# A change to a kernel

A Trainium2 kernel in Tile. Each change is traced through the code before it is run; then its result is given, and at the end why.

## The inputs

From the reference program:

~~~python
D_MODEL = 1024
BATCH = 1
SEQ = 2048
DEPTH = 1
DEC_BATCH = 8
DEC_SEQ = 8
PAST_LEN = 16384
PAGE_SIZE = 128
D_MIX = 2 * D_MODEL
W_POOL = D_MIX // 2
W_LRU = D_MIX - W_POOL
POOL_WINDOWS = (2, 4, 8, 16)
N_POOL_GROUPS = 4
POOL_GROUP = W_POOL // N_POOL_GROUPS
POOL_BUF = 15
LRU_HEADS = 8
LRU_HEAD_DIM = W_LRU // LRU_HEADS
CONV_WIDTH = 4
CONV_BUF = CONV_WIDTH - 1
LRU_C = 8.0
NORM_EPS = 1e-6
D_IN = 2 * W_POOL + 2 * W_LRU
kernel_name = "hymba_pool_rglru_decoder_step"
_drawn_inputs = setup_inputs
def setup_inputs(seed: int = 0) -> dict:
    key = jax.random.key(seed)
    ks = jax.random.split(key, 20)
    f32 = jnp.float32
    a0 = jax.random.uniform(ks[15], (DEPTH, W_LRU), f32, 0.9, 0.999)
    a_base = a0 ** (1.0 / LRU_C)
    return {
        "x_prompt": jax.random.normal(ks[0], (BATCH, SEQ, D_MODEL), f32),
        "x_sample": jax.random.normal(ks[1], (DEC_BATCH, DEC_SEQ, D_MODEL), f32),
        "state_pool": jax.random.normal(ks[2], (DEPTH, DEC_BATCH, POOL_BUF, W_POOL), f32),
        "state_conv": jax.random.normal(ks[3], (DEPTH, DEC_BATCH, CONV_BUF, W_LRU), f32),
        "state_lru": 0.5 * jax.random.normal(ks[4], (DEPTH, DEC_BATCH, W_LRU), f32),
        "norm_pre": 1.0 + 0.1 * jax.random.normal(ks[5], (DEPTH, D_MODEL), f32),
        "norm_post": 1.0 + 0.1 * jax.random.normal(ks[6], (DEPTH, D_MODEL), f32),
        "w_in": jax.random.normal(ks[7], (DEPTH, D_MODEL, D_IN), f32) * D_MODEL ** -0.5,
        "pool_w": jax.random.normal(ks[8], (DEPTH, N_POOL_GROUPS, POOL_GROUP, POOL_GROUP), f32) * POOL_GROUP ** -0.5,
        "pool_scale": 1.0 + 0.1 * jax.random.normal(ks[9], (DEPTH, W_POOL), f32),
        "conv_w": jax.random.normal(ks[10], (DEPTH, CONV_WIDTH, W_LRU), f32) * CONV_WIDTH ** -0.5,
        "conv_b": 0.02 * jax.random.normal(ks[11], (DEPTH, W_LRU), f32),
        "lru_wa": jax.random.normal(ks[12], (DEPTH, LRU_HEADS, LRU_HEAD_DIM, LRU_HEAD_DIM), f32) * LRU_HEAD_DIM ** -0.5,
        "lru_ba": 0.02 * jax.random.normal(ks[13], (DEPTH, W_LRU), f32),
        "lru_wx": jax.random.normal(ks[14], (DEPTH, LRU_HEADS, LRU_HEAD_DIM, LRU_HEAD_DIM), f32) * LRU_HEAD_DIM ** -0.5,
        "lru_bx": 0.02 * jax.random.normal(ks[16], (DEPTH, W_LRU), f32),
        "lru_lam": jnp.log(a_base) - jnp.log1p(-a_base),
        "w_out": jax.random.normal(ks[17], (DEPTH, D_MIX, D_MODEL), f32) * D_MIX ** -0.5,
    }
def setup_inputs(seed=0):
    import zlib
    import numpy as np
    out = dict(_drawn_inputs(seed))
    spreads = {}
    factors = {'lru_ba': 8.0, 'lru_bx': 7.673}
    for name, (base, spread) in spreads.items():
        noise = np.random.default_rng([zlib.crc32(name.encode()), seed]).standard_normal(out[name].shape)
        drawn = base * np.exp(spread * noise) if base else spread * noise
        out[name] = __import__('jax').numpy.asarray(drawn.astype(out[name].dtype))
    for name, factor in factors.items():
        out[name] = (out[name] * factor).astype(out[name].dtype)
    return out
~~~

## The kernel

This version passes the check below. Parts that the changes do not touch are left out, as marked.

~~~python
import math
from contextlib import ExitStack
import numpy as np
import concourse.bass as bass
import concourse.tile as tile
from concourse import mybir
from concourse._compat import with_exitstack
F32 = mybir.dt.float32
F32R = mybir.dt.float32r
I32 = mybir.dt.int32
AF = mybir.ActivationFunctionType
ALU = mybir.AluOpType
P = 128
D = 1024
KT = D // P
T_P = 2048
N_S, S_S = 8, 8
T_ALL = T_P + N_S * S_S
CW = 426
CHUNKS = [(s, min(s + CW, T_ALL)) for s in range(0, T_ALL, CW)]
NCH = len(CHUNKS)
LAST = NCH - 1
XO = 16
XR = [(s - (XO if e == T_ALL else 0), e) for s, e in CHUNKS]
assert all(b - a <= CW for a, b in XR)
PW = T_P - CHUNKS[LAST][0]
PB = 15
CB = 3
SP_ST = PB + S_S
SC_ST = CB + S_S
W_LRU_LAST = PW + N_S * SC_ST
TW = max(PB + CW, W_LRU_LAST, 512)
EW = max(PB + CW, PB + PW + N_S * SP_ST, 512)
NG = 4
WINDOWS = (2, 4, 8, 16)
NH = 8
NBLK = 16
EPS = 1e-6
LOG2E = 1.4426950408889634
LN2_HI = 0.693359375
LN2_LO = -2.12194440e-4
ROUND = 12582912.0
PIECE = 512
C_SCALE, C_CW, C_CB, C_BA, C_BX, C_LAM, C_NP = 0, 8, 40, 48, 56, 64, 72
N_PAR = 80
WIN_LATE = (3,)
T3, T1, T2, T4 = range(4)
# ... lines 48 to 54 stand in the diff
N_FILL = 2
R_AT = 7
N_TT = (T_ALL + P - 1) // P
@with_exitstack
def hymba_kernel(
    ctx: ExitStack,
    tc: tile.TileContext,
# ... lines 62 to 67 stand in the diff
    w_out: bass.AP,
    par: bass.AP,
    norm_post: bass.AP,
    st_pool: bass.AP,
    st_conv: bass.AP,
    st_lru: bass.AP,
    y: bass.AP,
    o_pool: bass.AP,
    o_conv: bass.AP,
    o_lru: bass.AP,
):
    nc = tc.nc
    sb = ctx.enter_context(tc.tile_pool(name="sb", bufs=1))
    ps = ctx.enter_context(tc.tile_pool(name="ps", bufs=4, space=bass.MemoryType.PSUM))
    def t_tile(name, dtype=F32):
        return sb.tile([P, TW], dtype, tag="t", bufs=T_BUFS, name=name)
    def e_tile(name):
        return sb.tile([P, EW], F32, tag="e", bufs=E_BUFS, name=name)
    def raw_tile(name):
        return sb.tile([P, 512], F32, tag="raw", bufs=RAW_BUFS, name=name)
    def half_tile(name, dtype=F32R):
        return sb.tile([P, 2, 4 * P], dtype, tag="whl", bufs=8, name=name)
    def z_psum(name):
        return ps.tile([P, 512], F32, tag="z", bufs=4, name=name)
    def s_psum(name):
        return ps.tile([P, 512], F32, tag="s", bufs=4, name=name)
    def split(hi, lo, src, hi_eng, lo_eng):
        if hi_eng is nc.scalar:
            hi_eng.copy(out=hi, in_=src)
        else:
            hi_eng.tensor_copy(out=hi, in_=src)
        lo_eng.tensor_tensor(out=lo, in0=src, in1=hi.bitcast(F32), op=ALU.subtract)
    nc.scalar.preload_act_table_set("natural_log_exp_and_others")
    parT = sb.tile([P, N_PAR], F32, name="parT")
    def col(base, i):
        return parT[:, base + i:base + i + 1]
    ones = sb.tile([P, P], F32, name="ones")
    nc.vector.memset(ones, 1.0)
    epsT = sb.tile([P, 2], F32, name="epsT")
# ... lines 107 to 116 stand in the diff
    lam4 = sb.tile([P, NH], F32, name="lam4")
    def softplus4():
        lam = parT[:, C_LAM:C_LAM + NH]
        V = nc.vector
        s8 = sb.tile([P, 6, NH], F32, name="s8")
        n8 = sb.tile([P, NH], I32, name="n8")
        z, n, r, q, e, m = (s8[:, i, :] for i in range(6))
        V.tensor_scalar(out=m, in0=lam, scalar1=-1.0, scalar2=0.0, op0=ALU.mult, op1=ALU.max)
        V.scalar_tensor_tensor(out=z, in0=lam, scalar=-1.0, in1=lam, op0=ALU.mult, op1=ALU.max)
        V.tensor_scalar(out=n, in0=z, scalar1=LOG2E, scalar2=126.0, op0=ALU.mult, op1=ALU.min)
        V.tensor_scalar(out=n, in0=n, scalar1=ROUND, scalar2=-ROUND, op0=ALU.add, op1=ALU.add)
        V.scalar_tensor_tensor(out=r, in0=n, scalar=LN2_HI, in1=z, op0=ALU.mult, op1=ALU.subtract)
        V.scalar_tensor_tensor(out=r, in0=n, scalar=LN2_LO, in1=r, op0=ALU.mult, op1=ALU.add)
        V.tensor_scalar(out=r, in0=r, scalar1=-1.0, scalar2=None, op0=ALU.max)
        V.tensor_scalar(out=q, in0=r, scalar1=1.0 / math.factorial(8), scalar2=None, op0=ALU.mult)
        for i in range(7, 0, -1):
            V.scalar_tensor_tensor(out=q, in0=q, scalar=1.0 / math.factorial(i), in1=r, op0=ALU.add, op1=ALU.mult)
        V.tensor_scalar(out=n, in0=n, scalar1=-1.0, scalar2=127.0, op0=ALU.mult, op1=ALU.add)
        V.tensor_copy(out=n8, in_=n)
        V.tensor_scalar(out=n8, in0=n8, scalar1=23, scalar2=None, op0=ALU.logical_shift_left)
        V.scalar_tensor_tensor(out=e, in0=q, scalar=1.0, in1=n8.bitcast(F32), op0=ALU.add, op1=ALU.mult)
        V.tensor_scalar(out=q, in0=e, scalar1=2.0, scalar2=None, op0=ALU.add)
        V.reciprocal(out=q, in_=q)
        V.tensor_tensor(out=e, in0=e, in1=q, op=ALU.mult)
        V.tensor_tensor(out=r, in0=e, in1=e, op=ALU.mult)
        V.tensor_scalar(out=q, in0=r, scalar1=1.0 / 15, scalar2=None, op0=ALU.mult)
        for i in range(6, 0, -1):
            V.scalar_tensor_tensor(out=q, in0=q, scalar=1.0 / (2 * i + 1), in1=r, op0=ALU.add, op1=ALU.mult)
        V.scalar_tensor_tensor(out=q, in0=q, scalar=1.0, in1=e, op0=ALU.add, op1=ALU.mult)
        V.scalar_tensor_tensor(out=q, in0=q, scalar=2.0, in1=m, op0=ALU.mult, op1=ALU.add)
        V.tensor_scalar(out=lam4, in0=q, scalar1=4.0, scalar2=None, op0=ALU.mult)
    mixed = tc.dram_tile([P, NBLK, T_ALL], F32, name="mixed")
    def load_w(blk):
        t = []
        for h in range(2):
            r = raw_tile(f"wr{blk}_{h}")
            nc.sync.dma_start(out=r, in_=w_in[blk, :, 512 * h:512 * (h + 1)])
            t.append(half_tile(f"w{blk}_{h}"))
            split(t[h][:, 0, :], t[h][:, 1, :], r, nc.scalar, nc.gpsimd)
        return t
    def load_small(src, n, name):
        r = raw_tile(name + "r")
        nc.sync.dma_start(out=r[:, :n], in_=src)
        return split_small(r, n, name)
    def split_small(r, n, name):
        t = sb.tile([P, 2, 512], F32R, tag="sw", bufs=1, name=name)
        split(t[:, 0, :n], t[:, 1, :n], r[:, :n], nc.scalar, nc.gpsimd)
        return t
    wtd = tc.dram_tile([P, 4, KT, PIECE], F32, name="wtd")
    s2d = tc.dram_tile([P, N_PAIR, 2, PIECE], F32, name="s2d")
    def tp_tile(name):
        return sb.tile([P, 512], F32, tag="tp", bufs=4, name=name)
    def half_slot(name, dtype):
        return sb.tile([P, KT * CW], dtype, tag="xn", bufs=2 * NCH, name=name)
    xn = [None] * NCH
    xraw = [None] * NCH
    def load_x(c, k0, k1):
        lo, hi = XR[c]
        W = hi - lo
        if xraw[c] is None:
            xraw[c] = half_slot(f"xr{c}", F32)
        dst = xraw[c][:, k0 * W:k1 * W].rearrange("p (k t) -> p k t", t=W)
        return nc.sync.dma_start(out=dst, in_=xt[:, k0:k1, lo:hi])
    def x_part(c, k):
        lo, hi = XR[c]
        W = hi - lo
        if xraw[c] is not None:
            return xraw[c][:, k * W:(k + 1) * W]
        t = raw_tile(f"x{c}_{k}")[:, :W]
        nc.sync.dma_start(out=t, in_=xt[:, k, lo:hi])
# ... lines 187 to 192 stand in the diff
        t = tok_box[i] = slot[:hi - lo, pos * D:(pos + 1) * D]
        nc.sync.dma_start(out=t, in_=x[lo:hi, :])
    def tok_square(i):
        t = tok_box[i]
        nc.scalar.activation(out=t, in_=t, func=AF.Square, accum_out=tok[:t.shape[0], 0, i:i + 1])
    def tok_rsqrt(i0, i1):
        V = nc.vector
        ms, u, r = (tok[:, i, i0:i1] for i in range(3))
        V.tensor_scalar(out=ms, in0=ms, scalar1=1.0 / D, scalar2=EPS, op0=ALU.mult, op1=ALU.add)
        nc.scalar.activation(out=r, in_=ms, func=AF.Ln)
        nc.scalar.activation(out=r, in_=r, func=AF.Exp, scale=-0.5)
# ... lines 204 to 227 stand in the diff
        if xn[c] is None:
            xn[c] = half_slot(f"xh{c}", F32R), half_slot(f"xl{c}", F32R)
        los = []
        def lo():
            if los:
                p, src = los.pop(0)
                lo_part(c, p, src, lo_engs[p.start // W * len(lo_engs) // KT])
        for k in range(KT):
            src = x_part(c, k)
            last = nc.vector.scalar_tensor_tensor(
                out=src, in0=src, scalar=col(C_NP, k), in1=r, op0=ALU.mult, op1=ALU.mult)
            n = 1 if xraw[c] is None or (c == 1 and k < 2) else 2
            if n == 1 or k % 2:
                k0 = k + 1 - n
                if n == 2:
                    src = xraw[c][:, k0 * W:(k + 1) * W]
                p = slice(k0 * W, (k + 1) * W)
                nc.scalar.copy(out=xn[c][0][:, p], in_=src)
                lo()
                los.append((p, src))
# ... lines 248 to 254 stand in the diff
        eng.tensor_tensor(out=xn[c][1][:, p], in0=src, in1=xn[c][0][:, p].bitcast(F32), op=ALU.subtract)
    def w_k(w, k):
        if len(w) == 2:
            return (w[k // 4][:, i, (k % 4) * P:(k % 4 + 1) * P] for i in range(2))
        o = k % 2 * 256 + w[4] * P
        return (w[k // 2][:, i, o:o + P] for i in range(2))
    def z_k(out, w, c, k, ext=False):
        W = XR[c][1] - XR[c][0]
        o = 0 if ext or c < LAST else XO
        wh, wl = w_k(w, k)
        xh, xl = (xn[c][i][:, k * W + o:(k + 1) * W] for i in range(2))
        nc.tensor.matmul(out, lhsT=wh, rhs=xh, start=(k == 0), stop=False)
        nc.tensor.matmul(out, lhsT=wh, rhs=xl, start=False, stop=False)
        nc.tensor.matmul(out, lhsT=wl, rhs=xh, start=False, stop=(k == KT - 1))
    def z_matmul(w, c, name, ext=False):
        lo, hi = XR[c] if ext else CHUNKS[c]
        out = z_psum(name)[:, :hi - lo]
        for k in range(KT):
            z_k(out, w, c, k, ext)
        return out
    def mm3(out, terms):
        n = len(terms)
        for i, (wh, wl, ah, al) in enumerate(terms):
# ... lines 278 to 282 left out
    def hist_tile(name):
        return sb.tile([P, 16], F32, tag="hist", bufs=4, name=name)
    def pool_evac(blk, j, c, Z, hist, rs):
        E = e_tile(f"e{blk}_{c}")
        W = CHUNKS[c][1] - CHUNKS[c][0]
        if c == 0:
            nc.gpsimd.memset(E[:, 0:PB], 0.0)
        elif hist is not None:
            nc.gpsimd.tensor_copy(out=E[:, 0:PB], in_=hist[:, :PB])
        if rs is not None:
            nc.vector.tensor_tensor(out=E[:, PB:PB + W], in0=Z, in1=rs, op=ALU.mult)
        elif c < LAST:
            nc.scalar.copy(out=E[:, PB:PB + W], in_=Z)
        else:
            if hist is None:
                nc.scalar.copy(out=E[:, 0:PB + PW], in_=Z[:, XO - PB:XO + PW])
                Z = Z[:, XO:]
            else:
                nc.scalar.copy(out=E[:, PB:PB + PW], in_=Z[:, :PW])
            nc.scalar.copy(
                out=seq8(E, PB + PW, SP_ST, PB, S_S),
                in_=Z[:, PW:].rearrange("p (s t) -> p s t", t=S_S),
            )
            sp = sb.tile([P, N_S, PB], F32, tag="sp", bufs=2, name=f"sp{blk}")
# ... lines 307 to 313 left out
    def pool_window(blk, g, c, E):
# ... lines 315 to 318 left out
        while sh < w:
            dst = (t_tile if g == 0 and c < LAST else e_tile)(f"s{blk}_{c}_{sh}")
            last = 2 * sh == w
            first = PB if last else 2 * sh - 1
# ... lines 323 to 328 left out
        W = CHUNKS[c][1] - CHUNKS[c][0]
        if c < LAST:
            nc.vector.scalar_tensor_tensor(
                out=d[:, :W], in0=S[:, PB:PB + W], scalar=1.0 / w, in1=E[:, PB:PB + W],
                op0=ALU.mult, op1=ALU.subtract)
        else:
            nc.vector.scalar_tensor_tensor(
                out=d[:, :PW], in0=S[:, PB:PB + PW], scalar=1.0 / w, in1=E[:, PB:PB + PW],
                op0=ALU.mult, op1=ALU.subtract)
            nc.vector.scalar_tensor_tensor(
                out=d[:, PW:W].rearrange("p (s t) -> p s t", t=S_S),
                in0=seq8(S, PB + PW, SP_ST, PB, S_S), scalar=1.0 / w,
                in1=seq8(E, PB + PW, SP_ST, PB, S_S), op0=ALU.mult, op1=ALU.subtract)
            op = sb.tile([P, N_S + 1, PB], F32, tag="op", bufs=1, name=f"op{blk}")
# ... lines 343 to 345 left out
        if c == 0:
            f = t_tile(f"df{blk}")
            nc.vector.tensor_tensor(out=f[:, :w - 1], in0=S[:, PB:PB + w - 1], in1=rcnt[:, :w - 1], op=ALU.mult)
            nc.vector.tensor_tensor(out=d[:, :w - 1], in0=f[:, :w - 1], in1=E[:, PB:PB + w - 1], op=ALU.subtract)
# ... lines 350 to 356 left out
    def pool_mm(g, c, ds, sgs, pw):
        Ys = []
        for j in range(2):
            Y = s_psum(f"y{2 * g + j}_{c}")[:, :CHUNKS[c][1] - CHUNKS[c][0]]
            mm3(Y, [
                (pw[:, 0, 256 * k + P * j:256 * k + P * (j + 1)], pw[:, 1, 256 * k + P * j:256 * k + P * (j + 1)],
# ... lines 363 to 366 left out
        lo, hi = CHUNKS[c]
# ... lines 368 to 372 left out
    def load_pw(g):
        return load_small(pool_w[g], 512, f"pw{g}")
    def fold_load(g, q):
        r = raw_tile(f"wt{g}_{q}")
        nc.sync.dma_start(out=r, in_=w_pt[g, q])
        h = sb.tile([P, EW], F32R, tag="e", bufs=E_BUFS, name=f"wth{g}_{q}")[:, :512]
        l = sb.tile([P, 512], F32R, tag="raw", bufs=RAW_BUFS, name=f"wtl{g}_{q}")
        split(h, l, r, nc.scalar, nc.gpsimd)
        return h, l
    def fold_mm(g, q, hr, pw):
        F = s_psum(f"f{g}_{q}")
        for kk in range(2):
            o = [256 * i + P * kk for i in range(2)]
            mm3(F[:, 256 * kk:256 * (kk + 1)], [
                (hr[0][:, o[i]:o[i] + P], hr[1][:, o[i]:o[i] + P],
                 pw[:, 0, 256 * i:256 * (i + 1)], pw[:, 1, 256 * i:256 * (i + 1)]) for i in range(2)])
        t = wA[q]
        split(t[:, 0, :], t[:, 1, :], F, nc.scalar, nc.vector)
    def fold_q(g, q, pw):
        fold_mm(g, q, fold_load(g, q), pw)
    def w_combos():
        for k in range(KT):
            r = {}
            for i, j in ((0, 0), (1, 1), (0, 1), (1, 0)):
                r[i, j] = tp_tile(f"wo{k}_{i}{j}")
                nc.sync.dma_start(
                    out=r[i, j], in_=w_out[(8 * i + k) * P:(8 * i + k + 1) * P, PIECE * j:PIECE * (j + 1)])
            def sub(j, o, a, b):
                nc.vector.tensor_tensor(out=o, in0=a, in1=b, op=ALU.subtract)
# ... lines 402 to 410 left out
    def load_in(t, blk):
        for h in range(2):
            r = raw_tile(f"wr{blk}_{h}")
            nc.sync.dma_start(out=r, in_=w_in[blk, :, 512 * h:512 * (h + 1)])
            split(t[h][:, 0, :], t[h][:, 1, :], r, nc.scalar, nc.gpsimd)
    def pool_direct(g, c, ds, sgs):
        lo, hi = CHUNKS[c]
# ... lines 418 to 422 left out
    def pool_tail(g, c, ds, sgs, pw):
        pool_out(g, c, sgs, pool_mm(g, c, ds, sgs, pw))
    def conv_stage(b, c, U, hist):
        W = CHUNKS[c][1] - CHUNKS[c][0]
        E = e_tile(f"u{b}_{c}")
        n = W if c < LAST else W_LRU_LAST
        if c < LAST:
            nc.scalar.copy(out=E[:, CB:CB + W], in_=U)
        else:
            nc.scalar.copy(out=E[:, CB:CB + PW], in_=U[:, :PW])
            nc.scalar.copy(
# ... lines 434 to 443 left out
        nc.scalar.activation(
            out=xs, in_=U if c < LAST else E[:, CB:CB + n], func=AF.Identity,
            scale=col(C_CW + 8 * CB, b), bias=col(C_CB, b))
# ... lines 447 to 464 left out
    def gate_matmuls(b, c, xh, xl):
        lw = lws[:, :, 256 * (b % 2):256 * (b % 2) + 256]
        n = xh.shape[-1]
        R = s_psum(f"r{b}_{c}")[:, :n]
        I = s_psum(f"i{b}_{c}")[:, :n]
        mm3(R, [(lw[:, 0, 0:P], lw[:, 1, 0:P], xh, xl)])
        mm3(I, [(lw[:, 0, P:2 * P], lw[:, 1, P:2 * P], xh, xl)])
        return R, I
    def lru_gates(b, c, xs, R, I):
        n = xs.shape[-1]
        rv = half_tile(f"rv{b}_{c}", F32)
        r, v = rv[:, 0, :n], rv[:, 1, :n]
        gi = t_tile(f"tg{b}_{c}")[:, :n]
        nc.scalar.activation(out=r, in_=R, func=AF.Sigmoid, bias=col(C_BA, b))
        nc.scalar.activation(out=gi, in_=I, func=AF.Sigmoid, bias=col(C_BX, b))
        nc.scalar.activation(out=r, in_=r, func=AF.Tanh, scale=lam4[:, b:b + 1])
        nc.scalar.activation(out=v, in_=r, func=AF.Identity, bias=ones[:, 0:1])
        nc.gpsimd.tensor_tensor(out=gi, in0=gi, in1=xs, op=ALU.mult)
        return r, gi, v
    def lru_scan(b, c, r, gi, v, prev_h):
# ... lines 485 to 488 left out
        nc.scalar.activation(out=v, in_=v, func=AF.Identity, scale=2.0, bias=neg1)
# ... lines 490 to 494 left out
            out=h, data0=v, data1=gi, initial=0.0 if c == 0 else prev_h, op0=ALU.mult, op1=ALU.add)
        nh = None
        if c < LAST:
            nh = hist_tile(f"hh{b}_{c}")[:, 0:1]
            nc.gpsimd.tensor_copy(out=nh, in_=h[:, CW - 1:CW])
        return h, nh
    def lru_out(b, c, h, sg):
        lo, hi = CHUNKS[c]
        W = hi - lo
        if c < LAST:
            nc.gpsimd.tensor_tensor(out=sg, in0=sg, in1=h, op=ALU.mult)
        else:
            nc.gpsimd.tensor_copy(out=ol[:, b, 0:1], in_=h[:, PW - 1:PW])
            nc.gpsimd.tensor_copy(
                out=ol[:, b, 1:].rearrange("p (s t) -> p s t", t=1), in_=seq8(h, PW, SC_ST, SC_ST - 1, 1))
            nc.gpsimd.tensor_tensor(out=sg[:, :PW], in0=sg[:, :PW], in1=h[:, :PW], op=ALU.mult)
            s3 = sg[:, PW:W].rearrange("p (s t) -> p s t", t=S_S)
            nc.gpsimd.tensor_tensor(out=s3, in0=s3, in1=seq8(h, PW, SC_ST, CB, S_S), op=ALU.mult)
    def lru_store(s):
        b, c = STEPS[s]
# ... lines 515 to 534 stand in the diff
        p = slice(k * CW, (k + 1) * CW)
        V.scalar_tensor_tensor(out=xn[0][1][:, p], in0=x_part(0, k), scalar=col(C_NP, k),
                               in1=xn[0][0][:, p].bitcast(F32), op0=ALU.mult, op1=ALU.subtract)
    xn[0] = half_slot("xh0", F32R), half_slot("xl0", F32R)
    slots = [half_slot(f"tok{i}", F32) for i in range(3)]
    r0 = sb.tile([P, LATE], F32, tag="late", bufs=1, name="r0")[:, :CW]
# ... lines 541 to 625 stand in the diff
            R0 = r_rows(0)
            A.copy(out=r0, in_=R0)
            for j in range(2):
                E, prevE0[j] = pool_evac(j, j, 0, Z0[j], None, r0)
                Es.append(E)
            for j in range(2):
                V.tensor_tensor(out=sgs0[j], in0=Z0[2 + j], in1=r0, op=ALU.mult)
        pend = (0, 0, ds0, sgs0, pw0)
        todo_silu = [(sg, sg) for sg in sgs0]
        prev = prevE0
        LO_ENGS = {2: [V], 3: [V, G, V, G], 4: [V, G]}
        for c in range(1, NCH):
            n = c + 1 if c < LAST else None
            W = CHUNKS[c][1] - CHUNKS[c][0]
            Z = [(s_psum if c == 1 else z_psum)(f"v{j}_{c}")[:, :W] for j in range(2)]
            E, ds, sgs = [None, None], [], []
            def evac(j):
                E[j], prev[j] = pool_evac(j, j, c, Z[j], prev[j], None)
            def gate(j, at=None, then=None, ps_tile=z_psum):
                Zg = ps_tile(f"g{j}_{c}")[:, :W]
# ... lines 646 to 652 stand in the diff
                for sg, Zg in todo_silu:
                    A.activation(out=sg, in_=Zg, func=AF.Silu)
# ... lines 655 to 670 stand in the diff
                Zg.append(gate(1, R2_AT, lambda: r2.append(r_rows(2))))
# ... lines 672 to 700 stand in the diff
            pool_out(0, c - 1, pend[3], Ys)
            if c == LAST:
                Ys = pool_mm(0, c, ds, sgs, pw0)
                pw = load_pw(1)
                hr = [fold_load(1, 0)]
            if c > 1:
# ... lines 707 to 713 stand in the diff
                fold_mm(1, 0, hr[0], pw)
                pool_out(0, c, sgs, Ys)
            pend = (0, c, ds, sgs, pw0)
    for q in range(1, 4):
        fold_q(1, q, pw)
    for j in range(2):
        load_in(wB[2 * j:2 * j + 2], 10 + j)
    combos = w_combos()
    for g in range(1, NG):
        prevE = [None, None]
        for c in range(NCH):
            with tc.issue_after(stores[-1].ins):
                for _ in range(3):
                    next(combos, None)
            W = CHUNKS[c][1] - CHUNKS[c][0]
            ds, sgs = [], []
            def values():
                for j in range(2):
                    blk = 2 * g + j
                    Z = z_matmul(wA[2 * j:2 * j + 2] if c == LAST else wA + [j], c, f"v{blk}_{c}", c == LAST)
                    if c == LAST and g + 1 == NG:
# ... lines 735 to 742 stand in the diff
                        load_in(wB[2 * j:2 * j + 2], blk + 10)
                    sg = t_tile(f"sg{blk}_{c}")[:, :W]
                    nc.scalar.activation(out=sg, in_=Z, func=AF.Silu)
                    sgs.append(sg)
# ... lines 747 to 755 stand in the diff
                values()
                if c == LAST - 1:
                    for j in range(2):
                        load_in(wA[2 * j:2 * j + 2], 2 * g + j)
                gate_blocks()
            if c < LAST:
                pool_direct(g, c, ds, sgs)
            pend = (g, c, ds, sgs, pw)
    wu, wgl = wv
    late = sb.tile([P, LATE], F32, tag="late", bufs=1, name="late")
    stc = late[:, 0:192].rearrange("p (b s t) -> p b s t", b=NH, t=CB)
    stl = late[:, 192:256].rearrange("p (b s) -> p b s", b=NH)
    oc = late[:, 256:472].rearrange("p (b t) -> p b t", b=NH)
    ol = late[:, 472:544].rearrange("p (b t) -> p b t", b=NH)
    with tc.issue_after(stores[-1].ins):
        nc.sync.dma_start(out=stc, in_=st_conv)
        nc.sync.dma_start(out=stl, in_=st_lru)
    with tc.issue_after(last.ins):
        softplus4()
    TILES = [(s, min(s + P, T_ALL)) for s in range(0, T_ALL, P)]
    SHORT = len(TILES) - 1
    def w_job(blk, h, box):
        def load():
            r = raw_tile(f"wr{blk}_{h}")
            nc.sync.dma_start(out=r, in_=w_in[blk, :, 512 * h:512 * (h + 1)])
            return r
        def work(r, lo_eng):
            t = half_tile(f"w{blk}_{h}")
# ... lines 784 to 786 left out
    def gate_w_job(b):
        def load():
            r = raw_tile(f"lw{b}")[:, :256]
            nc.sync.dma_start(out=r, in_=lru_w[b])
# ... lines 791 to 797 left out
    for b in range(NH):
        js = [[], [], [], [], []]
        if b == 0:
            js[0].append(gate_w_job(0))
        if b + 1 < NH:
            js[0].append(gate_w_job(b + 1))
            js[1].append(w_job(17 + b, 0, w_box))
            js[2].append(w_job(17 + b, 1, w_box))
            js[4] += [w_job(25 + b, h, w_box) for h in range(2)]
        for c in range(NCH):
            jobs[b, c] = js[c]
    def run_jobs(js, engs):
        rs = [j[0]() for j in js]
        for i, (j, r) in enumerate(zip(js, rs)):
            j[1](r, engs[i % len(engs)])
    wslots, acc_t = {}, []
    def region(r, k, i):
        p = r * KT + k
        if p // PER_SLOT not in wslots:
            wslots[p // PER_SLOT] = half_slot(f"ws{p // PER_SLOT}", F32R)
# ... lines 818 to 821 left out
    def w_load(j, k):
        n_wld[0] += 1
        r = stage(f"w{j}_{k}", n_wld[0] % 2)
        if j in W_SRC:
            i, h = W_SRC[j]
            src = w_out[(8 * i + k) * P:(8 * i + k + 1) * P, PIECE * h:PIECE * (h + 1)]
# ... lines 828 to 836 left out
    def acc(i):
        while len(acc_t) <= i:
            j = len(acc_t)
            if j < 2 * ACC_SLOT:
                if j % ACC_SLOT == 0:
                    acc_slot[0] = half_slot(f"ac{j}", F32)
# ... lines 843 to 847 left out
    ACC_SLOT = KT * CW // PIECE
    acc_slot = [None]
    def stage(name, e):
        return (raw_tile, tp_tile)[e](name)
    def load_a(i, q, e):
        lo, hi = TILES[i]
# ... lines 854 to 857 left out
    def fg_tile(name, dtype=F32R):
        return sb.tile([P, 2, 512], dtype, tag="fg", bufs=1, name=name)
    def split_a(name, src, lo_eng=None, tile_fn=None):
        t = (tile_fn or half_tile)(name)
        split(t[:, 0, :], t[:, 1, :], src, nc.scalar, lo_eng or nc.vector)
        return t
    def tt(out, a, b, op=ALU.subtract, eng=None):
        (eng or nc.vector).tensor_tensor(out=out, in0=a, in1=b, op=op)
    def product(bank, a, r, start, stop, c0=0, c1=PIECE):
        for k in range(KT):
# ... lines 868 to 872 left out
            nc.tensor.matmul(out, lhsT=al, rhs=wh, start=False, stop=stop and k == KT - 1)
    def product_short(bank, a, r):
        for k in range(KT):
            ah = a[k // 4][:, (k % 4) * P:(k % 4 + 1) * P]
            for i in range(2):
                nc.tensor.matmul(bank, lhsT=ah, rhs=region(r, k, i), start=(k == 0 and i == 0),
                                 stop=(k == KT - 1 and i == 1))
    A = {}
# ... lines 881 to 888 left out
    def prep_11(g, tile_fn=None):
        A["p1", g] = [split_a(f"a11_{g}_{e}", raws["a", g][e], None, tile_fn if e == 0 else None) for e in range(2)]
    def load_s3(g):
        raws["b", g] = [[load_a(2 * g + i, 0, e) for i in range(2)] for e in range(2)]
    def prep_s3(g):
        A["p7", g] = []
        for e in range(2):
            r11, r21 = raws["b", g][e]
            tt(r21, r11, r21)
            A["p7", g].append(split_a(f"s3_{g}_{e}", r21))
    def p1_mm(g):
        bank["a", g] = new_bank(f"p1_{g}")
        product(bank["a", g], A["p1", g], 0, True, True)
    def p1_out(g):
        nc.scalar.copy(out=acc(g), in_=bank["a", g])
# ... lines 904 to 906 left out
    def p7(g):
        b = new_bank(f"p7_{g}")
        product(b, A["p7", g], 1, True, True)
        tt(acc(N_PAIR + g), b, acc(g), ALU.add)
    def short_a(q):
        lo, hi = TILES[SHORT]
# ... lines 913 to 927 left out
    def prep_s2(g):
        A["p6", g] = []
        for e in range(2):
# ... lines 931 to 933 left out
            A["p6", g].append(split_a(f"s2_{g}_{e}", x1))
            nc.sync.dma_start(out=s2d[:, g, e, :], in_=x1)
    def prep_22(g):
        A["p4", g] = [split_a(f"a22_{g}_{e}", rr["z", g][e]) for e in range(2)]
    def prep_s1(g):
        A["p5", g] = [split_a(f"s1_{g}_{e}", rr["y", g][e]) for e in range(2)]
    def p6(g):
        b = new_bank(f"p6_{g}")
        product(b, A["p6", g], 2, True, True)
        tt(acc(2 * N_PAIR + g % 2), b, acc(g), ALU.add)
        tt(acc(N_PAIR + g), b, acc(N_PAIR + g), ALU.add)
    def p4(g):
        b = bank["c", g] = new_bank(f"p4_{g}")
        product(b, A["p4", g], 1, True, True)
        tt(acc(2 * N_PAIR + 2 + g % 2), b, acc(N_PAIR + g), ALU.add)
    def stats(i, n=P):
        return sb.tile([P, 8], F32, tag="st", bufs=3, name=f"st{i}")[:n]
    def load_res(i):
        lo, hi = TILES[i]
# ... lines 953 to 960 left out
    def rsqrt_cols(st, n_sq):
        V = nc.vector
        ms, r, u = st[:, 5:6], st[:, 6:7], st[:, 7:8]
        V.tensor_scalar(out=ms, in0=st[:, 0:1], scalar1=1.0 / D, scalar2=EPS, op0=ALU.mult, op1=ALU.add)
# ... lines 965 to 967 left out
        V.tensor_scalar(out=u, in0=ms, scalar1=-0.5, scalar2=None, op0=ALU.mult)
        V.reciprocal(out=r, in_=r)
        V.tensor_scalar(out=u, in0=u, scalar1=r, scalar2=r, op0=ALU.mult, op1=ALU.mult)
        V.tensor_scalar(out=r, in0=u, scalar1=1.5, scalar2=r, op0=ALU.add, op1=ALU.mult)
        return r
    def finish(i, os, r, xs):
        lo, hi = TILES[i]
# ... lines 975 to 981 left out
    def p5(g):
        b = new_bank(f"p5_{g}")
        product(b, A["p5", g], 0, True, True)
# ... lines 985 to 1001 left out
    def prep_12(g):
        A["p2", g] = [split_a(f"a12_{g}_{e}", rr["w", g][e]) for e in range(2)]
    def prep_s4(g):
        A["p3", g] = []
        for e in range(2):
            s2 = rr["s", g][e]
            tt(s2, rr["w", g][e], s2)
            A["p3", g].append(split_a(f"s4_{g}_{e}", s2))
    R21, R22 = 2, 1
    def p2(g):
        b = bank["d", g] = new_bank(f"p2_{g}")
        product(b, A["p2", g], R21, True, True)
        tt(acc(g), b, acc(g), ALU.add)
    def p3(g):
        b = bank["e", g] = new_bank(f"p3_{g}")
        product(b, A["p3", g], R22, True, True)
# ... lines 1018 to 1025 left out
    def p3_last(g):
        V = nc.vector
        i = 2 * g
        lo, hi = TILES[i]
# ... lines 1030 to 1035 left out
        ys = [raw_tile(f"y{i}_{h}") for h in range(2)]
# ... lines 1037 to 1040 left out
        for h, a in enumerate(halves):
            product(bs[h], A["p3", g], R22, True, True, a.start, a.stop)
        for h, a in enumerate(halves):
# ... lines 1044 to 1054 left out
    def short_1():
# ... lines 1056 to 1058 left out
        nc.scalar.copy(out=S_["fg"][:, 0, :], in_=b)
# ... lines 1060 to 1070 left out
        lo, hi = TILES[SHORT]
# ... lines 1072 to 1084 left out
    held = []
# ... lines 1086 to 1106 left out
    def gate_sg(s):
        b, c = STEPS[s]
        W = CHUNKS[c][1] - CHUNKS[c][0]
        sg = t_tile(f"lsg{b}_{c}")[:, :W]
        nc.scalar.activation(out=sg, in_=S[s]["G"], func=AF.Sigmoid)
        S[s]["sg"] = sg
    def gate_sg_mul(s):
        nc.vector.tensor_tensor(out=S[s]["sg"], in0=S[s]["sg"], in1=S[s]["G"], op=ALU.mult)
# ... lines 1115 to 1117 left out
    def gates(s):
        b, c = STEPS[s]
        t = S[s]
        R, I = gate_matmuls(b, c, *t["x"])
        t["rgv"] = lru_gates(b, c, t["xs"], R, I)
    lws = None
    V, G = nc.vector, nc.gpsimd
# ... lines 1125 to 1127 left out
    with tc.manual_schedule():
        for s, (b, c) in enumerate(STEPS):
            t = S[s] = {}
            last_b = b == NH - 1
            js = jobs[b, c]
            jr = [j[0]() for j in js]
# ... lines 1134 to 1136 left out
            if s == 0:
                pool_tail(*pend)
                lws = sb.tile([P, 2, 512], F32R, tag="sw", bufs=1, name="lws")
# ... lines 1140 to 1157 left out
            t["G"] = z_matmul(w_box[24 + b], c, f"lg{b}_{c}")
            for j, r in zip(js, jr):
# ... lines 1160 to 1206 left out
    gp = sb.tile([P, D], F32, tag="sw", bufs=1, name="gp")
# ... lines 1208 to 1235 left out
    for i, (n, g) in enumerate(order):
# ... lines 1237 to 1259 left out
            S_["a2"] = short_a(1)
        elif (n, g) == ("p6", N_PAIR - 1):
            load_region(2, "b21", 0, 8)
        elif (n, g) == ("p4", N_PAIR - 1):
            load_region(1, "b22", 0, 8)
        elif (n, g) == ("p3", 0):
            short_3(0)
            short_3(1)
            short_out()
T_BUFS = 9
RAW_BUFS = 4
E_BUFS = 4
_OUTS = [
    ((T_ALL, D), "float32"),
    ((8, P, N_S + 1, PB), "float32"),
    ((P, NH, (N_S + 1) * CB), "float32"),
    ((P, NH, N_S + 1), "float32"),
]
def _lay_out(inp):
    f = {k: np.asarray(v) for k, v in inp.items()}
# ... lines 1280 to 1285 stand in the diff
    def cols(v):
        return v.reshape(-1, P).T
    par = np.concatenate(
        [cols(f["pool_scale"][0]), cols(f["conv_w"][0].reshape(-1)), cols(f["conv_b"][0]), cols(f["lru_ba"][0]),
         cols(f["lru_bx"][0]), cols(f["lru_lam"][0]), cols(f["norm_pre"][0])], axis=1)
    norm_post = np.broadcast_to(f["norm_post"][0], (P, D))
# ... lines 1292 to 1298 stand in the diff
    from concourse.bass_utils import run_bass_kernel_spmd as _run
    nc = _bacc.Bacc("TRN2", target_bir_lowering=False, num_devices=1,
                      dynamic_dma_scratch_size=1024)
    arrays, args = {}, []
    for name, a in _lay_out(inputs).items():
        a = np.ascontiguousarray(a)
        arrays[f"in_{name}"] = a
        args.append(nc.dram_tensor(f"in_{name}", a.shape, mybir.dt.from_np(a.dtype), kind="ExternalInput").ap())
    for i, (shape, dtype) in enumerate(_OUTS):
        args.append(nc.dram_tensor(f"out_{i}", shape, mybir.dt.from_np(np.dtype(dtype)), kind="ExternalOutput").ap())
    with tile.TileContext(nc, schedule_with_timeline_sim=True) as tc:
        hymba_kernel(tc, *args)
    r = _run(nc, [arrays], core_ids=[0]).results[0]
    y, op, oc, ol = (r[f"out_{i}"] for i in range(len(_OUTS)))
    y_p = y[:T_P].reshape(1, T_P, D)
    y_s = y[T_P:].reshape(N_S, S_S, D)
    op = op.transpose(2, 3, 0, 1).reshape(N_S + 1, PB, D)
    oc = oc.reshape(P, NH, N_S + 1, CB).transpose(2, 3, 1, 0).reshape(N_S + 1, CB, D)
    ol = ol.transpose(2, 1, 0).reshape(N_S + 1, D)
    c = np.ascontiguousarray
    return (c(y_p), c(y_s), c(op[None, :1]), c(oc[None, :1]), c(ol[None, :1]),
            c(op[None, 1:]), c(oc[None, 1:]), c(ol[None, 1:]))
~~~

## The check

Each version is built for the chip and then run in the instruction-level simulator with its race detector on. The run must end, and the outputs must be finite and agree with the reference within bounds. A version can fail by a data race, a semaphore race, a deadlock, NaN or inf, wrong values, a read of memory that it has not written, or a refusal by the build. The simulator fills memory that was never written with NaN and refuses most reads of bytes that still belong to an earlier tile. Tile gives a tile its slot at its first write; tiles of one tag take their slots in the order in which the code first writes them, while other ready work may be reordered; a deadlock over slots is found when the kernel is built.

## Change 1, to the kernel above

~~~diff
--- before.py
+++ after.py
@@ -48,7 +48,7 @@
 PER_SLOT = KT * CW // (2 * PIECE)
 N_PAIR = T_P // (2 * P)
 LATE = 544
-R1_AT = 5
+R1_AT = 13
 R0_AT = 2
 R2_AT = 4
 N_WARM = 8
@@ -62,6 +62,7 @@
     xt: bass.AP,
     x: bass.AP,
     w_in: bass.AP,
+    w_pair: bass.AP,
     w_pt: bass.AP,
     pool_w: bass.AP,
     lru_w: bass.AP,
@@ -107,10 +108,12 @@
     nc.vector.memset(epsT[:, 0:1], EPS)
     nc.vector.memset(epsT[:, 1:2], -1.0)
     epsT, neg1 = epsT[:, 0:1], epsT[:, 1:2]
-    ident = sb.tile([P, P], F32, name="ident")
-    nc.gpsimd.memset(ident, 1.0)
-    nc.gpsimd.affine_select(out=ident, in_=ident, pattern=[[-1, P]], compare_op=ALU.is_equal, fill=0.0,
+    ident = sb.tile([P, P], F32R, name="ident")
+    eye = sb.tile([P, P], F32, tag="sw", bufs=1, name="eye")
+    nc.gpsimd.memset(eye, 1.0)
+    nc.gpsimd.affine_select(out=eye, in_=eye, pattern=[[-1, P]], compare_op=ALU.is_equal, fill=0.0,
                             base=0, channel_multiplier=1)
+    nc.vector.tensor_copy(out=ident, in_=eye)
     rcnt = sb.tile([P, PB], F32, name="rcnt")
     for i in range(PB):
         nc.gpsimd.memset(rcnt[:, i:i + 1], 1.0 / (i + 1))
@@ -187,6 +190,7 @@
         return t
     tok = sb.tile([P, 3, N_TT], F32, name="tok")
     nc.vector.memset(tok, 1.0)
+    rs = sb.tile([P, 2, N_TT], F32R, name="rs")
     tok_box = {}
     def load_tok(i, slot, pos):
         lo, hi = i * P, min((i + 1) * P, T_ALL)
@@ -204,24 +208,20 @@
         V.tensor_tensor(out=u, in0=ms, in1=r, op=ALU.mult)
         V.scalar_tensor_tensor(out=u, in0=u, scalar=-0.5, in1=r, op0=ALU.mult, op1=ALU.mult)
         V.scalar_tensor_tensor(out=r, in0=u, scalar=1.5, in1=r, op0=ALU.add, op1=ALU.mult)
-    diags = {}
+        V.tensor_copy(out=rs[:, 0, i0:i1], in_=r)
+        V.tensor_tensor(out=rs[:, 1, i0:i1], in0=r, in1=rs[:, 0, i0:i1].bitcast(F32), op=ALU.subtract)
     def r_parts(c):
         lo, hi = XR[c]
         for i in range(lo // P, (hi - 1) // P + 1):
             n = min(P, T_ALL - i * P)
             yield i, n, max(lo, i * P), min(hi, i * P + n)
-    def r_diag(c):
-        lo = XR[c][0]
-        dg = diags[c] = tp_tile(f"dg{c}")
-        for i, n, a, b in r_parts(c):
-            nc.scalar.activation(out=dg[:n, a - lo:b - lo], in_=ident[:n, a - i * P:b - i * P], func=AF.Copy,
-                                 scale=tok[:n, 2, i:i + 1])
     def r_rows(c):
         lo, hi = XR[c]
         R = s_psum(f"r{c}")[:, :hi - lo]
         for i, n, a, b in r_parts(c):
-            nc.tensor.matmul(R[:, a - lo:b - lo], lhsT=ones[:n, :], rhs=diags[c][:n, a - lo:b - lo],
-                             start=True, stop=True)
+            for h in range(2):
+                nc.tensor.matmul(R[:, a - lo:b - lo], lhsT=rs[:n, h, i:i + 1].to_broadcast([n, P]),
+                                 rhs=ident[:n, a - i * P:b - i * P], start=h == 0, stop=h == 1)
         return R
     def normalise(c, r, lo_engs, squares={}, reload={}):
         W = XR[c][1] - XR[c][0]
@@ -248,7 +248,8 @@
                 for j in squares.get(k, ()):
                     tok_square(j)
                     if j in reload:
-                        load_tok(reload[j], slots[2], j % 3)
+                        i, slot, pos = reload[j]
+                        load_tok(i, slots[slot], pos)
         lo()
         return last
     def lo_part(c, p, src, eng):
@@ -515,20 +516,15 @@
         lo, hi = CHUNKS[c]
         nc.sync.dma_start(out=mixed[:, 8 + b, lo:hi], in_=S[s]["sg"])
     V, G, A = nc.vector, nc.gpsimd, nc.scalar
-    WST = {0: 0, 1: 1, 8: 2}
-    wst = half_slot("wst", F32)
-    w9r = [raw_tile(f"w9r{h}") for h in range(2)]
-    wt = {b: [half_tile(f"w{b}_{h}") for h in range(2)] for b in (0, 1, 8, 9)}
-    wA, wB = wt[0] + wt[1], wt[8] + wt[9]
-    def stage_w(b, h0, h1):
-        o = 1024 * WST[b]
-        nc.sync.dma_start(out=wst[:, o + 512 * h0:o + 512 * h1], in_=w_in[b, :, 512 * h0:512 * h1])
-    def w_src(b, h):
-        return wst[:, 1024 * WST[b] + 512 * h:1024 * WST[b] + 512 * (h + 1)] if b in WST else w9r[h]
-    def w_hi(b, h, eng):
-        (eng.copy if eng is A else eng.tensor_copy)(out=wt[b][h][:, 0, :], in_=w_src(b, h))
-    def w_lo(b, h, eng):
-        eng.tensor_tensor(out=wt[b][h][:, 1, :], in0=w_src(b, h), in1=wt[b][h][:, 0, :].bitcast(F32), op=ALU.subtract)
+    wA, wB = ([half_tile(f"w{n}{q}") for q in range(4)] for n in "AB")
+    wraw = [[raw_tile(f"wr{i}{q}") if (i + q) % 2 == 0 else tp_tile(f"wr{i}{q}") for q in range(4)] for i in range(2)]
+    def load_wq(i, q, eng=nc.sync):
+        eng.dma_start(out=wraw[i][q], in_=w_pair[i, q])
+    def wq_hi(i, q, eng):
+        (eng.copy if eng is A else eng.tensor_copy)(out=(wA, wB)[i][q][:, 0, :], in_=wraw[i][q])
+    def wq_lo(i, q, eng):
+        w = (wA, wB)[i][q]
+        eng.tensor_tensor(out=w[:, 1, :], in0=wraw[i][q], in1=w[:, 0, :].bitcast(F32), op=ALU.subtract)
     def x_hi(k):
         A.activation(out=xn[0][0][:, k * CW:(k + 1) * CW], in_=x_part(0, k), func=AF.Copy, scale=col(C_NP, k))
     def x_lo(k):
@@ -541,85 +537,62 @@
     Z0 = [z_psum(n)[:, :CW] for n in ("v0_0", "v1_0", "g0_0", "g1_0")]
     prevE0, ds0 = [None, None], []
     with tc.manual_schedule():
+        nc.sync.dma_start(out=parT, in_=par)
         load_x(0, 0, 1)
-        stage_w(0, 0, 1)
-        nc.sync.dma_start(out=parT, in_=par)
+        load_wq(0, 0)
         load_x(0, 1, 2)
-        stage_w(1, 0, 1)
-        load_x(0, 2, 4)
-        stage_w(0, 1, 2)
-        load_x(0, 4, 6)
-        stage_w(1, 1, 2)
-        load_x(0, 6, 8)
-        stage_w(8, 0, 2)
-        for i in range(3, 7):
-            load_tok(i, slots[i // 6 * 2], i % 3)
-        for h in range(2):
-            nc.sync.dma_start(out=w9r[h], in_=w_in[9, :, 512 * h:512 * (h + 1)])
+        load_wq(1, 0)
+        for q in range(1, 4):
+            for k in range(2 * q, 2 * q + 2):
+                load_x(0, k, k + 1)
+            for i in range(2):
+                load_wq(i, q)
+        for n, i in enumerate((3, 4, 5, 6)):
+            load_tok(i, slots[n // 3], n % 3)
         for k in range(0, KT, 2):
             load_x(1, k, k + 2)
-        for i in range(3):
-            load_tok(i, slots[1], i)
-        for i in range(7, 9):
-            load_tok(i, slots[2], i % 3)
-        pw0r = raw_tile("pw0r")
-        nc.sync.dma_start(out=pw0r, in_=pool_w[0])
-        load_x(2, 0, 8)
+        for n, i in enumerate((0, 1, 2, 7, 8)):
+            load_tok(i, slots[(n + 4) // 3], (n + 4) % 3)
         warm = s_psum("warm")[:, :P]
         def ones_mm(n):
             for _ in range(n):
                 nc.tensor.matmul(warm, lhsT=ones, rhs=ones, start=True, stop=True)
         ones_mm(N_WARM)
         x_hi(0)
-        w_hi(0, 0, V)
+        wq_hi(0, 0, V)
         x_lo(0)
-        w_lo(0, 0, V)
+        wq_lo(0, 0, V)
         x_hi(1)
         x_lo(1)
-        w_hi(1, 0, V)
-        w_lo(1, 0, G)
-        for k in range(2, 4):
-            x_hi(k)
-            x_lo(k)
-        w_hi(0, 1, V)
-        w_lo(0, 1, V)
-        for k in range(4, 6):
-            x_hi(k)
-            x_lo(k)
-        w_hi(1, 1, V)
-        w_lo(1, 1, G)
-        for k in range(6, 8):
-            x_hi(k)
-            x_lo(k)
-        for h in range(2):
-            w_hi(8, h, A)
-            w_lo(8, h, G)
-        for i in range(3, 7):
+        wq_hi(1, 0, A)
+        wq_lo(1, 0, V)
+        for q in range(1, 4):
+            for k in range(2 * q, 2 * q + 2):
+                x_hi(k)
+                x_lo(k)
+            for i in range(2):
+                wq_hi(i, q, (V, A)[i])
+                wq_lo(i, q, V)
+        for i in (3, 4, 5, 6):
             tok_square(i)
-        for h in range(2):
-            w_hi(9, h, A)
-            w_lo(9, h, G)
-        load_tok(9, slots[2], 0)
-        load_x(3, 0, KT)
-        lag = 2
-        for k in range(KT + lag):
-            if k < KT:
-                z_k(Z0[0], wt[0], 0, k)
-            if k < lag + 1:
-                ones_mm(N_FILL)
-            if k >= lag:
-                z_k(Z0[1], wt[1], 0, k - lag)
+        load_tok(9, slots[1], 0)
+        pw0r = raw_tile("pw0r")
+        nc.sync.dma_start(out=pw0r, in_=pool_w[0])
+        load_x(2, 0, 8)
         tok_rsqrt(3, 7)
-        for k in range(KT):
-            z_k(Z0[2], wt[8], 0, k)
-        r_diag(1)
-        for k in range(KT):
-            if k == R1_AT:
-                r1 = r_rows(1)
-            z_k(Z0[3], wt[9], 0, k)
-        normalise(1, r1, [V], {1: (0,), 3: (1,), 5: (2,), 7: (7,)})
+        n = 0
+        for q in range(4):
+            for i in range(2):
+                for k in range(2 * q, 2 * q + 2):
+                    if n == R1_AT:
+                        r1 = r_rows(1)
+                    for j in range(2):
+                        z_k(Z0[2 * i + j], (wA, wB)[i] + [j], 0, k)
+                    if n < 2:
+                        ones_mm(N_FILL)
+                    n += 1
+        normalise(1, r1, [V], {1: (0,), 3: (1,), 5: (2,), 7: (7,)}, {0: (10, 1, 1), 1: (11, 1, 2), 2: (12, 2, 0)})
         tok_rsqrt(0, 3)
-        r_diag(0)
         pw0 = split_small(pw0r, 512, "pw0")
         Es, sgs0 = [], [t_tile(f"sg{j}_0")[:, :CW] for j in range(2)]
         def first_evac():
@@ -646,7 +619,7 @@
                 for k in range(KT):
                     if k == at:
                         then()
-                    z_k(Zg, wt[8 + j], c, k)
+                    z_k(Zg, wB + [j], c, k)
                 sgs.append(t_tile(f"sg{j}_{c}")[:, :W])
                 return sgs[j], Zg
             def silus():
@@ -655,16 +628,18 @@
             if c == 1:
                 for k in range(KT):
                     for j in range(2):
-                        z_k(Z[j], wt[j], c, k)
+                        z_k(Z[j], wA + [j], c, k)
                 Zg = [gate(0, R0_AT, first_evac, s_psum)]
                 for j in range(2):
                     evac(j)
+                load_tok(13, slots[2], 1)
                 for i in range(8, 10):
                     tok_square(i)
+                load_tok(14, slots[2], 2)
+                load_x(3, 0, KT)
                 tok_rsqrt(7, 10)
-                r_diag(2)
-                for i in range(10, 13):
-                    load_tok(i, slots[2], i % 3)
+                for i in range(10, 12):
+                    tok_square(i)
                 for j in range(2):
                     ds0.append(pool_window(j, 0, 0, Es[j]))
                 r2 = []
@@ -672,29 +647,28 @@
                 r = r2[0]
             else:
                 for k in range(KT):
-                    z_k(Z[0], wt[0], c, k)
+                    z_k(Z[0], wA + [0], c, k)
                     if k == R_AT and n:
                         r = r_rows(n)
                 evac(0)
                 silus()
+                if c == 2:
+                    for i in range(14, 17):
+                        tok_square(i)
+                    tok_rsqrt(14, 17)
                 if n and c not in WIN_LATE:
                     ds.append(pool_window(0, 0, c, E[0]))
                 for k in range(KT):
-                    z_k(Z[1], wt[1], c, k)
+                    z_k(Z[1], wA + [1], c, k)
                 evac(1)
             Ys = pool_mm(*pend)
             if c > 1:
                 Zg = [gate(0)]
             if n:
-                last = normalise(n, r, LO_ENGS[n], {1: (10,), 3: (11,), 5: (12,)} if c == 1 else {},
-                                 {i: i + 3 for i in range(10, 13)})
+                last = normalise(n, r, LO_ENGS[n], {1: (12,), 3: (13,)} if c == 1 else {},
+                                 {12: (15, 2, 0), 13: (16, 2, 1)})
             if c == 1:
-                for i in range(13, 17):
-                    tok_square(i)
-                    if i == 13:
-                        load_tok(16, slots[2], 1)
-                tok_rsqrt(10, 17)
-                r_diag(3)
+                tok_rsqrt(10, 14)
                 silus()
             while len(ds) < 2:
                 ds.append(pool_window(len(ds), 0, c, E[len(ds)]))
@@ -707,7 +681,6 @@
                 Zg.append(gate(1))
             todo_silu = Zg
             if c == 2:
-                r_diag(4)
                 normalise(0, r0, [G])
             if c == LAST:
                 silus()
@@ -735,8 +708,8 @@
                         wv.append(load_w(16 + 8 * j))
                     E, prevE[j] = pool_evac(blk, j, c, Z, prevE[j], None)
                     ds.append(pool_window(blk, g, c, E))
-            def gate_blocks():
-                for j in range(2):
+            def gate_blocks(js=(0, 1)):
+                for j in js:
                     blk = 2 * g + j
                     Z = z_matmul(wB[2 * j:2 * j + 2], c, f"g{blk}_{c}")
                     if c == LAST and g + 1 < NG:
@@ -747,9 +720,10 @@
             if c == 0 and g > 1:
                 pool_tail(*pend)
                 pw = load_pw(g)
-                gate_blocks()
-                for q in range(4):
-                    fold_q(g, q, pw)
+                for j in range(2):
+                    gate_blocks((j,))
+                    for q in range(2 * j, 2 * j + 2):
+                        fold_q(g, q, pw)
                 values()
             else:
                 wv = []
@@ -1280,6 +1254,8 @@
     x = np.concatenate([f["x_prompt"].reshape(T_P, D), f["x_sample"].reshape(N_S * S_S, D)], axis=0)
     xt = x.T.reshape(KT, P, T_ALL).transpose(1, 0, 2)
     w_in = f["w_in"][0].reshape(KT, P, 32, P).transpose(2, 1, 0, 3).reshape(32, P, KT * P)
+    w_pair = np.stack([w_in[[b, b + 1]].reshape(2, P, 4, 2, P).transpose(2, 1, 3, 0, 4).reshape(4, P, 512)
+                       for b in (0, 8)])
     w_pt = f["w_in"][0][:, :D].T.reshape(NG, 2, P, 4, 256).transpose(0, 3, 2, 1, 4).reshape(NG, 4, P, 512)
     pool_w = f["pool_w"][0].reshape(NG, 2, P, 256).transpose(0, 2, 1, 3).reshape(NG, P, 512)
     lru_w = np.concatenate([f["lru_wa"][0], f["lru_wx"][0]], axis=-1)
@@ -1292,7 +1268,7 @@
     st_pool = f["state_pool"][0].transpose(2, 0, 1).reshape(8, P, N_S, PB)
     st_conv = f["state_conv"][0].transpose(2, 0, 1).reshape(NH, P, N_S, CB).transpose(1, 0, 2, 3)
     st_lru = f["state_lru"][0].transpose(1, 0).reshape(NH, P, N_S).transpose(1, 0, 2)
-    return dict(xt=xt, x=x, w_in=w_in, w_pt=w_pt, pool_w=pool_w, lru_w=lru_w, w_out=f["w_out"][0], par=par,
+    return dict(xt=xt, x=x, w_in=w_in, w_pair=w_pair, w_pt=w_pt, pool_w=pool_w, lru_w=lru_w, w_out=f["w_out"][0], par=par,
                 norm_post=norm_post, st_pool=st_pool, st_conv=st_conv, st_lru=st_lru)
 def kernel(**inputs):
     import concourse.bacc as _bacc
~~~

### Trace

1. Hunks, in diff order.
- `R1_AT` goes from 5 to 13, and the argument `w_pair` is added.
- `ident` becomes F32R, copied from `eye` (tag "sw", bufs=1).
- A new tile `rs` [P,2,17] F32R holds the high and low parts of the row factors.
- The diagonal tiles go. `r_rows` multiplies a broadcast column of `rs` by `ident`, in two matmuls per part, in tag "s" banks.
- `reload` now carries (tile, slot, pos).
- `wst`, `w9r` and `wt` become `wA`, `wB` (8 "whl" tiles) and `wraw` (4 "raw", 4 "tp").
- The start-up order changes. Token loads and squares move over `slots[0..2]`, and `load_x(2)` and `load_x(3)` come later.
- `z_k` is called with `wA + [j]` or `wB + [j]`.
- `gate_blocks` takes `js`, and folds are interleaved with it.
- The host builds `w_pair` and adds it to the dict.

2. Arguments. The dict order is xt, x, w_in, w_pair, w_pt, and the signature has the same order. The stack is (2,4,P,512), so `w_pair[i, q]` is [P,512], the shape of a raw tile.

3. Weight layout. `reshape(2, P, 4, 2, P)` gives [j,p,q,kk,m], and the transpose gives [q,p,kk,j,m], so the column is kk*256 + j*128 + m. For a five-entry list `w_k` uses `w[k // 2]` and `o = k % 2 * 256 + w[4] * P`. For k=5, j=1 that is tile 2, offset 384, which is kk=1, j=1. Blocks b=0,1 feed values and 8,9 feed gates, as `Z0[2 * i + j]` expects. The layout agrees.

4. Readiness of the weights. For q=0..3 and i=0,1, `wq_hi` and `wq_lo` are each issued once, and `load_wq` fills each `wraw`. `wq_lo(1, 0, V)` follows `wq_hi(1, 0, A)`. All of these are traced before the `z_k` loop. That loop takes k=2q, 2q+1 for each i, so each of the four banks sees k=0..7 in order: start at 0, stop at 7. The groups lie in four "z" banks, so no `start` clears another group's bits. `n` runs 0..15 and meets 13 once, so `r1` exists.

5. Is the new `r_rows` product right? Out[m,t] = sum over p of rs[p,h,i]*ident[p,t], which is rs[t,h,i] on every output partition. The sum of both h is r to about the old precision, as `ident` is exact. Part 16 has n=64, contracting 64 rows with columns 0..63 of the identity. In a bank each part does start, then accumulate, then the next part starts. The Trainium skill's PSUM page says `first_mm` clears bits over the bank and leaves the data, so finished parts survive. No part is reopened.

6. Operands. Both matmul inputs are F32R, and each is written as F32R by Vector (`ident`, `rs[:, 0]`, `rs[:, 1]`). Part widths are 128,128,128,42; 86,128,128,84; 44,128,128,126; 2,128,128,128,40; 104,128,128,64: all even. The stationary operand has free step 0. The Trainium skill gives no rule against a zero free step, and its fast-weight-load range of column steps, -1023 to 1024, contains 0. Partition dim 0 still steps one row. A builder check on F32R broadcast cannot be seen; this stays a residual risk.

7. Token coverage and overwrites. First loads: 3,4,5 in slot 0; 6 at (1,0); 0 and 1 at (1,1),(1,2); 2, 7, 8 at (2,0),(2,1),(2,2).
- 9 takes (1,0) after square 6.
- 10, 11, 12 take (1,1),(1,2),(2,0) after squares 0, 1, 2 in `normalise(1)`.
- 13 takes (2,1) after square 7, and 14 takes (2,2) after square 8.
- 15 takes (2,0) after square 12, and 16 takes (2,1) after square 13.
Every overwrite follows its reader in the trace, and Tile adds the wait. A slot holds 3408 words against 3*1024.

8. Factor ranges. `r_rows(1)` needs tiles 3..6, from `tok_rsqrt(3, 7)`. `r_rows(0)` needs 0..3, from (0,3) and (3,7). `r_rows(2)` needs 6..9, from (3,7) and (7,10), with squares 7, 8, 9 before it. `r_rows(3)` needs 9..13, from (7,10) and from `tok_rsqrt(10, 14)` after squares 10..13, and is read at c=2. `r_rows(4)` needs 13..16, from (10,14) and from `tok_rsqrt(14, 17)` at c=2, and is read at c=3. Each `rs` column is written before it is read.

9. Can the "xn" tag, 10 slots, deadlock under the manual order? Up to `normalise(1)` the live tiles are xr0, slots 0-2, xr1, xh0, xl0, xr2, xh1, xl1: ten, with slot 0 finished after square 5. At `load_x(3, 0, KT)` xr3 needs an eleventh; slot 0 (or xr1, done after `normalise(1)`) serves. xh2 and xl2 need two more. Of slot 0, xr1 and slots 1, one went to xr3; slots 1 ended at square 11, traced before `normalise(2)`. xh3 and xl3 take xr2 and slots 2, which ended at square 16, traced before `normalise(3)`. xh4 and xl4 take xr0, done after `normalise(0)` at c=2, and xr3. Every release is earlier in program order, so no cycle forms.

10. "raw" and "tp". `wraw` uses exactly four of each. `pw0r` is the fifth raw tile, and its DMA follows every `wq_lo`, so a release precedes it. It is read later by `split_small`.

11. "sw". `eye` is last read by the copy into `ident`, and the next tile is `pw0`. One slot is enough.

12. "s" banks: warm, r1, v0_1, v1_1, g0_1, r0. The fifth needs warm, whose last filler is in the n<2 part of the loop. The sixth needs r1, last read in `normalise(1)`. Both lie earlier. Filler matmuls between Z0 matmuls are on a separate bank, on the same engine.

13. Space in bytes per partition.
- t 18432, e 8704, raw 8192, whl 32768, sw 4096, tp 8192, xn 136320: 216704.
- late 2176, hist 256, sp 960, op 544, fg 4096, st 96: 224832.
- parT, ones, epsT, ident, rcnt, lam4, s8, n8: about 1696; tok 224; new rs 160: 226912.
The limit, 229376 less the 1024 scratch requested, is about 228,200, leaving about 1,300. Tiles in left-out lines could narrow this, but growth is only 160.

14. Folds at c=0, g>1. `gate_blocks((j,))` reads only `wB`, while `fold_q` writes `wA[q]`, q=0,1 then 2,3, before `values()`. `c == LAST` is false there, so no weight reload happens between. Folds use "s" banks and gates "z". The interleave changes no data.

15. `wB` reload. `load_in(wB[2 * j:2 * j + 2], 10 + j)` rewrites the tiles in the two-tile layout after all g=0 gates, and later gates pass two-entry lists. `fold_mm(1, 0, ...)` rewrites `wA[0]` only after the c=LAST value matmuls. The order is sound.

16. Weighing. No data, slot or bank fault was found. The riskiest new access is `rs[:n, h, i:i + 1].to_broadcast([n, P])` as an F32R stationary operand; its bytes are closed by `V.tensor_copy(out=rs[:, 0, i0:i1], in_=r)` and the subtraction after it. The forecast is a pass, with a small residue for a builder rule or the thin space margin.

Verdict before the run: it passes the check (chance of passing: 87 in 100).

### Result

The version passed the check.

## Why change 1 passed

A near version deadlocked:

~~~text
DeadlockException: Deadlock detected!
Tile xl3_734 (needed by I-741, InstTensorTensor from kernel.py::256) is waiting for a slot of tag 'xn' of pool 'sb' (bufs=10); all of that tag's slots are held by tok2_118, xh0_114, xh1_325, xh2_560, xh3_733, xl0_115, xl1_326, xl2_561, xr0_127, xr3_477.
If the tiles on a line above must be live at the same time, raise bufs= for their tag or give some of them another tag.
  line 1284, in kernel: with tile.TileContext(nc, schedule_with_timeline_sim=True) as tc:
~~~

From that version to this one:

~~~diff
--- before.py
+++ after.py
@@ -653,4 +653,8 @@
                 evac(0)
                 silus()
+                if c == 2:
+                    for i in range(14, 17):
+                        tok_square(i)
+                    tok_rsqrt(14, 17)
                 if n and c not in WIN_LATE:
                     ds.append(pool_window(0, 0, c, E[0]))
@@ -678,7 +682,4 @@
             todo_silu = Zg
             if c == 2:
-                for i in range(14, 17):
-                    tok_square(i)
-                tok_rsqrt(14, 17)
                 normalise(0, r0, [G])
             if c == LAST:
~~~

The tightest place is tag "xn", with ten slots, inside `tc.manual_schedule()`. At c=2 the call `normalise(n, r, LO_ENGS[n], ...)` with n=3 first writes xh3 and xl3. Already held are xh0, xl0, xh1, xl1, xh2, xl2, xr3 and xr0, which waits for the later `normalise(0, r0, [G])`. That makes eight. The last two slots must come from xr2, finished in `normalise(2)`, and from `slots[2]`, whose last readers are the squares of tiles 14 to 16.

In the passing version `for i in range(14, 17): tok_square(i)` stands after `silus()` at c=2, before `normalise(3)`, so tok2 is released first.

In the near version the same loop stood in `if c == 2:` after `normalise(3)`. Its message lists exactly the eight tiles above plus xh3 and tok2_118, with xl3_734 waiting. xh3 had taken the slot of xr2. xl3 needed tok2, whose release lay behind it in the fixed order, so the build found a cycle.

The deciding rule comes from the message and the stated slot rule: a tile waits at its first write until a slot of its tag is free. A release that has to wait for that write, or for work that the manual order puts behind it on its engine, cannot supply that slot.

The trace in hindsight. The forecast was right. Step 9 decided it: it counted ten live tiles, followed each release, and placed the end of `slots[2]` at square 16, "traced before `normalise(3)`", which is the order that the near version broke. The part widths, factor ranges, 216704, 224832 and 226912 all agree with the printed code. The pass settles step 6's doubt whether the build accepts the F32R `to_broadcast` stationary operand, and step 13's doubt about space. Behaviour of that operand on a chip is not run. Step 13 rested on printed tiles only and said so.

To carry over. When staging buffers share a tag with later tiles under a manual schedule, list the holders at each first write once the tag is full. Check that the last reader of the buffer to be reused is issued before that write.
